# A change to a kernel

A Trainium2 kernel in raw Bass. Each change is traced through the code before it is run; then its result is given, and at the end why.

## The inputs

From the reference program:

~~~python
D_MODEL = 1024
BATCH = 1
SEQ = 512
DEPTH = 1
C_CONV = 512
CONV_WIDTH = 31
RW_HEADS = 8
RW_HEAD_DIM = 64
RW_WIDTH = RW_HEADS * RW_HEAD_DIM
LORA_W = 32
LORA_A = 32
LORA_G = 96
N_BRANCH = 2
PK_HEADS = 8
PK_DIM = 256
PK_HALF = PK_DIM // 2
N_KEYS = 128
N_EXPERTS = N_KEYS * N_KEYS
PK_TOPK = 16
EXPERT_BLOCK = 128
NORM_EPS = 1e-6
LN_EPS = 1e-5
GN_EPS = 64e-5
COL_CONV = 2 * C_CONV
COL_RKV = 3 * RW_WIDTH
COL_LORA = LORA_W + LORA_A + LORA_G
COL_GATE = N_BRANCH * D_MODEL
D_IN = COL_CONV + COL_RKV + COL_LORA + COL_GATE
kernel_name = 'hybrid_conv_rwkv7_peer_block'
_drawn_inputs = setup_inputs
def setup_inputs(seed: int = 0) -> dict:
    key = jax.random.key(seed)
    ks = jax.random.split(key, 40)
    f32 = jnp.float32
    L = DEPTH
    def nrm(k, shape, std):
        return jax.random.normal(k, shape, f32) * std
    def ones_noise(k, shape, base=1.0):
        return base + 0.05 * jax.random.normal(k, shape, f32)
    return {
        'x': jax.random.normal(ks[0], (BATCH, SEQ, D_MODEL), f32),
        'norm_mix_g': ones_noise(ks[1], (L, D_MODEL)),
        'w_in': nrm(ks[2], (L, D_MODEL, D_IN), D_MODEL ** -0.5),
        'conv_dw': nrm(ks[3], (L, CONV_WIDTH, C_CONV), CONV_WIDTH ** -0.5),
        'conv_dw_b': nrm(ks[4], (L, C_CONV), 0.02),
        'conv_ln_g': ones_noise(ks[5], (L, C_CONV)),
        'conv_ln_b': nrm(ks[6], (L, C_CONV), 0.02),
        'conv_pw': nrm(ks[7], (L, C_CONV, D_MODEL), C_CONV ** -0.5),
        'conv_pw_b': nrm(ks[8], (L, D_MODEL), 0.02),
        'rw_mu': jax.random.uniform(ks[9], (L, COL_RKV + COL_LORA), f32),
        'rw_w0': jax.random.uniform(ks[10], (L, RW_WIDTH), f32, -5.0, -1.0),
        'rw_w2': nrm(ks[11], (L, LORA_W, RW_WIDTH), 0.3 * LORA_W ** -0.5),
        'rw_a0': nrm(ks[12], (L, RW_WIDTH), 0.1),
        'rw_a2': nrm(ks[13], (L, LORA_A, RW_WIDTH), LORA_A ** -0.5),
        'rw_g2': nrm(ks[14], (L, LORA_G, RW_WIDTH), LORA_G ** -0.5),
        'rw_k_k': ones_noise(ks[15], (L, RW_WIDTH), 0.85),
        'rw_k_a': ones_noise(ks[16], (L, RW_WIDTH)),
        'rw_r_k': nrm(ks[17], (L, RW_HEADS, RW_HEAD_DIM), 0.1),
        'rw_gn_g': ones_noise(ks[18], (L, RW_WIDTH)),
        'rw_gn_b': nrm(ks[19], (L, RW_WIDTH), 0.02),
        'rw_w_o': nrm(ks[20], (L, RW_WIDTH, D_MODEL), RW_WIDTH ** -0.5),
        'w_out': nrm(ks[21], (L, D_MODEL, D_MODEL), D_MODEL ** -0.5),
        'norm_ffn_g': ones_noise(ks[22], (L, D_MODEL)),
        'peer_wq': nrm(ks[23], (L, D_MODEL, PK_HEADS * PK_DIM), D_MODEL ** -0.5),
        'peer_keys': nrm(ks[24], (L, PK_HEADS, 2, N_KEYS, PK_HALF), PK_HALF ** -0.5),
        'peer_u': nrm(ks[25], (L, N_EXPERTS, D_MODEL), D_MODEL ** -0.5),
        'peer_v': nrm(ks[26], (L, N_EXPERTS, D_MODEL), 0.25),
        'norm_f_g': ones_noise(ks[27], (D_MODEL,)),
    }
def setup_inputs(seed=0):
    import zlib
    import numpy as np
    out = dict(_drawn_inputs(seed))
    spreads = {}
    factors = {'conv_dw_b': 3.136,
     'conv_ln_b': 4.842,
     'conv_pw_b': 3.677,
     'rw_w2': 5.589,
     'rw_a0': 3.529,
     'rw_k_k': 12.095,
     'rw_gn_g': 3.119,
     'rw_gn_b': 15.329,
     'conv_ln_g': 3.101,
     'norm_ffn_g': 3.207}
    for name, (base, spread) in spreads.items():
        noise = np.random.default_rng([zlib.crc32(name.encode()), seed]).standard_normal(out[name].shape)
        drawn = base * np.exp(spread * noise) if base else spread * noise
        out[name] = __import__('jax').numpy.asarray(drawn.astype(out[name].dtype))
    for name, factor in factors.items():
        out[name] = (out[name] * factor).astype(out[name].dtype)
    return out
~~~

## The kernel

This version passes the check below. Parts that the changes do not touch are left out, as marked.

~~~python
from contextlib import ExitStack
import numpy as np
import concourse.bass as bass
from concourse import mybir
F32 = mybir.dt.float32
F32R = mybir.dt.float32r
U32 = mybir.dt.uint32
U16 = mybir.dt.uint16
ALU = mybir.AluOpType
ACT = mybir.ActivationFunctionType
AX = mybir.AxisListType
P = 128
D, T = 1024, 512
DC = D // P
CB = 512 // P
TAPS = 31
HEADS, HD = 8, 64
CHUNK = 64
TT = T // P
LW, LA, LG = 32, 32, 96
PKH, TOPK, NK = 8, 16, 128
NORM_EPS, LN_EPS, GN_EPS = 1e-6, 1e-5, 64e-5
C_ID, C_M1024, C_M512, C_HEAD1, C_CENTER, C_IOTA = range(6)
# ... lines 24 to 40 left out
G = 4
PRE = 2
NG = NK // G
DT = TT - 1
TD = DT * P
T_W = 32
NTB = TD // T_W
WI = TD // (2 * T_W)
NPRE = PRE * NG
PRE_W = 4 * WI
PRE_T = NPRE - PRE_W
# ... lines 52 to 58 stand in the diff
    def at(name, kb, shape, dt=F32):
        return nc.alloc_sbuf_tensor_at(name, shape, dt, offset=16512 + int(kb * KB))
    cst = at("cst", 0, [P, NCONST, P])
    sml = at("sml", 3, [P, NSMALL, HD])
    sel = at("sel", 5.5, [P, CB, HEADS])
    omka = at("omka", 5.625, [P, CB])
    omu = at("omu", 5.6875, [P, 14])
    rst = at("rst", 6, [P, T])
    vec = at("vec", 8, [P, NVEC])
    h = at("h", 12, [P, DC, T])
# ... lines 69 to 141 left out
    keys = at("keys", 48, [P, 2 * PKH, NK])
    tv = at("tv", 56, [P, TT, 2, PKH, TOPK])
    ti = at("ti", 60, [P, TT, 2, PKH, TOPK], U32)
    scr = at("scr", 64, [P, TT, NK])
# ... lines 146 to 150 left out
    cand = at("cand", 125, [P, PKH, TOPK, TOPK])
    cscr = at("cscr", 133, [P, 2, TOPK * TOPK])
    oneh = at("oneh", 157, [P, 2, TOPK, TOPK, PKH], U16)
    best = at("best", 181, [P, TT, PKH, TOPK])
    ci = at("ci", 167, [P, TT, PKH, TOPK], U32)
    c1 = at("c1", 169, [P, 2, P], U32)
    cw = at("cw", 170, [P, 2, TOPK, PKH], U16)
    iow = at("iow", 170.5, [P, TOPK, PKH], U16)
    tiw = at("tiw", 171, [P, 2, TOPK, PKH], U16)
# ... lines 160 to 169 stand in the diff
    vraw = at("vraw", 44, [P, G, D])
    vH = at("vH", 60, [P, G, D], F32R)
    vL = at("vL", 76, [P, G, D], F32R)
    ge = at("ge", 183, [P, 2, TD])
    aH = at("aH", 125, [P, G, TD], F32R)
# ... lines 175 to 181 stand in the diff
    identr = at("identr", 11, [P, P], F32R)
    ring = [at(f"ring{k}", o, [P, D]) for k, o in enumerate(RING)]
    spd = at("spd", 186.25, [P, SR])
    spg = at("spg", 186.3125, [P, SR])
    spa = at("spa", 186.375, [P, SR])
    ssq = at("ssq", 186.5, [P, TT])
    rtok = at("rtok", 11.5, [P, TT])
    rsf = at("rsf", 186.5625, [P, TT])
    gfb = at("gfb", 36, [P, D])
    yo = at("yo", 12, [P, TT, D])
    sqj = at("sqj", 28, [P, D])
    def C(i):
        return cst[:, i, :]
# ... lines 195 to 197 left out
    def bc1(a, n):
        return a.unsqueeze(2).broadcast_to([P, a.shape[1], n, a.shape[2]])
    def bc2(a, n):
        return a.unsqueeze(3).broadcast_to([P, a.shape[1], a.shape[2], n])
    def bc(col, n):
        return col.unsqueeze(2).broadcast_to([P, col.shape[1], n])
    def small(i):
        return sml[:, i, :].unsqueeze(1).unsqueeze(1).broadcast_to([P, 2, CB, HD])
# ... lines 206 to 234 left out
    with ExitStack() as ctx:
        def sem(name):
            return ctx.enter_context(nc.semaphore(name))
        units = [ctx.enter_context(nc.psum_tensor(f"unit{i}", [P, 2, 512], F32)) for i in range(4)]
        bank = [units[i // 2][:, i % 2, :] for i in range(8)]
        filled = [sem(f"bank{i}_filled") for i in range(8)]
        taken = [sem(f"bank{i}_taken") for i in range(8)]
        turn = {}
        fills, takes = [0] * 8, [0] * 8
        s_cst, s_lora, s_small, s_keys = (sem(n) for n in
                                          ["cst_loaded", "lora_loaded", "small_loaded", "keys_loaded"])
        s_x = [sem(f"x{i}_loaded") for i in range(4)]
        s_first, inverse4, rs_spread = sem("first_loaded"), sem("inverse4"), sem("rs_spread")
        sum_grown = sem("sum_grown")
# ... lines 249 to 255 stand in the diff
        zero_ready, idle_ready = sem("zero_ready"), sem("idle_ready")
        lerp_part, lora_part, lora_ready = (sem(n) for n in [
            "lerp_part", "lora_part", "lora_ready"])
        kk_squared, kk_root, knorm_ready = sem("kk_squared"), sem("kk_root"), sem("knorm_ready")
        cum_ready, exps_ready, affine_ready, rr_ready = (sem(n) for n in [
            "cum_ready", "exps_ready", "affine_ready", "rr_ready"])
        rk_ready, feats_ready, bonus_ready = (sem(n) for n in [
            "rk_ready", "feats_ready", "bonus_ready"])
        masked = sem("masked")
        ysq_ready, gdev_ready, o_high, o_ready = (sem(n) for n in ["ysq_ready", "gdev_ready", "o_high", "o_ready"])
        conv_out, cy_sq, cdev_ready, cy_scaled, cy_act, cy_swish, cy_high, cy_ready = (sem(n) for n in [
            "conv_out", "cy_sq", "cdev_ready", "cy_scaled", "cy_act", "cy_swish", "cy_high", "cy_ready"])
        gate_stored = [sem(f"gate{i}_stored") for i in range(2)]
# ... lines 269 to 276 stand in the diff
        wst_stored = [sem(f"wst{i}_stored") for i in range(2)]
        u_loaded = [sem(f"u{i}_loaded") for i in range(G)]
        v_loaded = [sem(f"v{i}_loaded") for i in range(G)]
        wg_loaded = [sem(f"wg{i}_loaded") for i in range(2)]
        uh_ready, ul_ready, scores_done, gelu_ready = (sem(n) for n in [
            "uh_ready", "ul_ready", "scores_done", "gelu_ready"])
        act_ready, ah_ready, al_ready = sem("act_ready"), sem("ah_ready"), sem("al_ready")
        vh_ready, unit_done, acc_begun, tile_done = (sem(n) for n in [
            "vh_ready", "unit_done", "acc_begun", "tile_done"])
# ... lines 286 to 295 left out
        def wait_low(eng, q, g):
            mine = [x for x in range(G) if (x in POOL_V) == (g in POOL_V)]
            eng.wait_ge(vl_pool if g in POOL_V else vl_dve, len(mine) * q + mine.index(g) + 1)
        def wait_filled(eng, name):
            eng.wait_ge(filled[turn[name][0]], turn[name][1])
        def wait_taken(eng, name):
            eng.wait_ge(taken[turn[name][0]], turn[name][2])
# ... lines 303 to 306 left out
        def ps(name):
            return bank[turn[name][0]]
# ... lines 309 to 311 left out
        def _(pe):
            def begin(name, b):
# ... lines 314 to 318 left out
                return bank[b]
# ... lines 320 to 356 left out
            def mean_square(name, b, total, nth):
                o = begin(name, b)
                pe.wait_ge(sum_grown, (nth + 1) * DC)
                mm(o[:, :], C(C_M1024), total[:, :]).then_inc(filled[b], 1)
            def piece(n, k0, k1):
                o = begin(f"w{n}", 6 + n % 2) if k0 == 0 else bank[6 + n % 2]
# ... lines 363 to 372 left out
            def idle(count, n):
                for _ in range(count):
                    mm(bank[7][:, 0:n], zeros[:, 0:P], zeros[:, 0:n])
# ... lines 376 to 380 left out
            for t in range(TT):
                last = mm(o[:, t:t + 1], rs[:, tile(t)], C(C_M1024)[:, 0:1], t == 0, t == TT - 1)
# ... lines 383 to 385 left out
            for t in range(TT):
                last = mm(bank[3][:, tile(t)], root4[:, t:t + 1].broadcast_to([P, P]), C(C_ID))
# ... lines 388 to 414 left out
            def to_channels(o, col):
                for i in range(CB):
                    for q in range(2):
                        hd = q * CB + i
                        last = mm(o[half(q), i * P:(i + 1) * P], col[:, hd:hd + 1].broadcast_to([P, HD]), C(C_ID))
# ... lines 420 to 432 left out
            def products(t, which):
# ... lines 434 to 444 left out
                if which == 2:
                    for k in range(2):
                        last = mm(u[:, k, 256:512], C(C_HEAD1), pk[:, 2 * k:2 * k + 2, :])
                    last.then_inc(fill_sem(f"rk{t}"), 1)
            def token_major(t):
                pe.wait_ge(feats_ready, t + 1)
                for parts in ((("nktT", nkt), ("vT", v_in[:, :, tile(t)])), (("beT", be), ("keT", ke))):
                    u = begin_unit(*[f"{name}{t}" for name, _ in parts])
                    for k, (name, src) in enumerate(parts):
                        for i in range(CB):
                            last = pe.transpose(u[:, k, i * P:(i + 1) * P], src[:, i, :], C(C_ID))
# ... lines 456 to 585 left out
            def centre(t):
                u = begin_unit(f"gc{t}")
                wait_taken(pe, f"SR{t}")
                mm(u[:, 0, :], C(C_CENTER), yt[:, :, tile(t)]).then_inc(fill_sem(f"gc{t}"), 1)
# ... lines 590 to 602 left out
            def conv_mean():
                u = begin_unit("cmean")
                pe.wait_ge(conv_out, CB)
                for i in range(CB):
                    last = mm(u[:, 0, :], C(C_M512), cy[:, i, :], i == 0, i == CB - 1)
                last.then_inc(fill_sem("cmean"), 1)
            def conv_square(n, k0, k1):
                u = begin_unit("cvar")
                def one(t, i):
                    pe.wait_ge(cy_sq, i + 1)
                    last = mm(u[:, 0, t:t + 1], csq[:, i, tile(t)], C(C_M512)[:, 0:1],
# ... lines 614 to 617 left out
            def conv_back():
                u = begin_unit("cdev")
                pe.wait_ge(cdev_ready, 1)
                for t in range(TT):
                    last = mm(u[:, 0, tile(t)], cdev[:, t:t + 1].broadcast_to([P, P]), C(C_ID))
# ... lines 623 to 763 left out
            for t in range(TT):
                last = mm(o[:, t:t + 1], rs2[:, tile(t)], C(C_ID)[:, 0:1], t == 0, t == TT - 1)
# ... lines 766 to 768 left out
            for k in range(2):
                o = begin(f"ht{k}", 6 + k)
                for c in range(DC // 2):
                    src = slice(c * P, (c + 1) * P)
                    mm(o[:, src], h2H[:, 4 * k + c, TD:], identr[:, :], c == 0, False)
                    last = mm(o[:, src], h2L[:, 4 * k + c, TD:], identr[:, :], False, c == DC // 2 - 1)
                last.then_inc(fill_sem(f"ht{k}"), 1)
            for k in range(2):
                o = begin(f"xs{k}", 3 * k)
                for c in range(DC // 2):
                    last = pe.transpose(o[:, c * P:(c + 1) * P], x1[:, 4 * k + c, TD:], C(C_ID))
                last.then_inc(fill_sem(f"xs{k}"), 1)
            def scores(n, s, quarter=None):
                for k in range(3 * DC) if quarter is None else range(6 * quarter, 6 * quarter + 6):
# ... lines 783 to 785 left out
                    if k == 2 * DC:
                        pe.wait_ge(ul_ready, n + 1)
# ... lines 788 to 790 left out
                    last = mm(bank[4 + s][:, 0:TD], u[:, s, c, :], x[:, c, 0:TD], k == 0, k == 3 * DC - 1)
# ... lines 792 to 795 left out
            with pe.Fori(0, PRE_T // 4 - 1) as i:
                for j in range(4):
                    scores(4 * i + j, j % 2)
            def across(name, b, src):
                o = begin(name, b)
                for t in range(DT):
                    last = pe.transpose(o[:, tile(t)], src(t), C(C_ID))
                last.then_inc(fill_sem(name), 1)
            pe.sem_inc(wmm_done, 4)
            scores(PRE_T - 4, 0)
            scores(PRE_T - 3, 1)
            scores(PRE_T - 2, 0)
            pe.wait_ge(ee_ready, 1)
            across("gtT", 2, lambda t: best[:, t].rearrange("p a b -> p (a b)"))
            pe.wait_ge(ee_picked, TT)
            across("e2T", 1, lambda t: ee[:, t, 1, :])
            across("e1T", 0, lambda t: ee[:, t, 0, :])
            scores(PRE_T - 1, 1)
            for b in range(8):
                pe.wait_ge(taken[b], takes[b])
            with pe.Fori(0, WI) as i:
# ... lines 817 to 823 stand in the diff
                        for k in range(4):
                            last = mm(o[:, k * P:(k + 1) * P], oh2[:, b, k, :], rh[:, b, k, :])
                        last.then_inc(wmm_done, 1)
                        scores(PRE_T + 4 * i + j, j % 2, b)
            pe.wait_ge(wst_ready, 2 + 16 * WI)
            for t in range(DT):
                for c in range(DC):
                    last = pe.matmul(acc[t][:, c // 4, (c % 4) * P:(c % 4 + 1) * P], x1[:, c, tile(t)], C(C_ID),
                                     start=c % 4 == 0, stop=False, is_transpose=True, skip_group_check=True)
            last.then_inc(acc_begun, 1)
            pe.sem_inc(unit_done, G)
            def unit(q, g, final=False):
                pe.wait_ge(al_ready, G * q + g + 3)
# ... lines 837 to 845 left out
            def group(q, more):
                for g in range(G):
                    unit(q, g, not more and g == G - 1)
                    if more and g % 2:
                        scores(NPRE + 2 * (q + 1) + g // 2, g // 2)
            scores(NPRE, 0)
            scores(NPRE + 1, 1)
            with pe.Fori(0, NG // 2 - 1) as i:
                group(2 * i, True)
                group(2 * i + 1, True)
            group(NG - 2, True)
            group(NG - 1, False)
        @block.sync
        def _(sp):
# ... lines 860 to 874 left out
            with sp.Fori(1, NW // WRAW) as i:
                for s in range(WRAW):
                    sp.wait_ge(wl_ready, WRAW * i + s - WRAW + 1)
                    sp.dma_start(wraw[:, s, :, :], wall[bass.ds(WRAW * i + s, 1)].rearrange(
                        "o p c n -> p (o c) n")).then_inc(w_loaded[s], 16)
            def load_u(row, slot):
                src = uT[row] if isinstance(row, int) else uT[bass.ds(row, 1)].rearrange("o p c n -> p (o c) n")
                sp.dma_start(uraw[:, slot, :, :], src).then_inc(u_loaded[slot], 16)
            def pre_row(i, j):
                return 2 * G * i + G * (j // 2) + j % 2
# ... lines 885 to 892 stand in the diff
                sp.wait_ge(gelu_ready, n + 3)
                dst = g_dram[n] if isinstance(n, int) else g_dram[bass.ds(n, 1)].rearrange("n p t -> p (n t)")
                sp.dma_start(dst, ge[:, s, :]).then_inc(g_stored[s], 16)
            wait_filled(sp, f"wo{DC - 1}")
            for j in range(4):
                load_u(pre_row(0, j), j)
            with sp.Fori(0, PRE_T // 4) as i:
                for j in range(4):
                    sp.wait_ge(ul_ready, 4 * i + j + 1)
# ... lines 902 to 904 left out
            for g in range(G):
                load_v(0, g)
            def beside_w(i, last):
                for j in range(4):
                    n = PRE_T + 4 * i + j
                    sp.wait_ge(ul_ready, n + 1)
                    load_u(G * (j // 2) + PRE + j % 2 if last else pre_row(PRE_T // 4 + i + 1, j), j)
                    if last and j == 3:
                        first_wg()
                    if j % 2:
# ... lines 915 to 929 stand in the diff
                beside_w(i, False)
            beside_w(WI - 1, True)
            for i in range(2):
                sp.wait_ge(wst_stored[i], 16 * NTB // 2)
                sp.wait_ge(g_stored[i], 16 * NPRE // 2)
            load_wg(1, 1)
            def group_loads(q, par, more):
                if more:
                    for s in range(2):
                        sp.wait_ge(ul_ready, NPRE + 2 * q + s + 1)
                        load_u(G * (q + 2) + PRE + s, 2 * par + s)
                for g in range(G):
                    if g == G - 1 and more:
                        sp.wait_ge(act_ready, G * q + 2 * G)
                        load_wg(q + 2, par)
                    wait_low(sp, q, g)
                    load_v(q + 1, g)
            with sp.Fori(0, NG // 2 - 1) as i:
                group_loads(2 * i, 0, True)
                group_loads(2 * i + 1, 1, True)
            group_loads(NG - 2, 0, False)
            sp.wait_ge(scores_done, NK)
# ... lines 952 to 958 left out
        def _(act):
            def fn(out, in_, f, **kw):
                return act.activation(out, in_, f, **kw)
# ... lines 962 to 969 left out
            def split_h(n):
# ... lines 971 to 975 left out
                fn(wH[:, n % WSPL, :, :], wraw[:, n % WRAW, :, :], ACT.Copy).then_inc(wh_ready, 1)
# ... lines 977 to 983 left out
            fn(wloH[:, :, :], wlo[:, :, :], ACT.Copy).then_inc(wloh_ready, 1)
# ... lines 985 to 989 left out
            for c in range(DC):
                act.wait_ge(h_new, c + 1)
                fn(hH[:, c, :], h[:, c, :], ACT.Copy).then_inc(h_high, 1)
            for name, dst, n, col in (("lora_a", lwa, LW + LA, 12), ("lora_b", lgs, LG, 13)):
                wait_filled(act, name)
                fn(dst[0:n, :], ps(name)[0:n, :], ACT.Copy, scale=omu[0:n, col:col + 1]).then_inc(lora_part, 1)
# ... lines 996 to 999 left out
            def decay_and_a(t):
# ... lines 1001 to 1008 left out
                for i in range(CB):
                    fn(kn[:, i, :], k_in[:, i, tile(t)], ACT.Copy, scale=vc("kk", i))
# ... lines 1011 to 1014 left out
            def r_scaled(t):
                if t:
                    wait_filled(act, f"rk{t - 1}")
                for i in range(CB):
                    last = fn(pk[:, i, :], r_in[:, i, tile(t)], ACT.Copy, scale=vc("rk", i))
# ... lines 1020 to 1025 left out
            for n in range(W_CONV):
                wait_filled(act, f"w{n}")
                dst = {"k": k_in, "r": r_in, "v": v_in}[KRV[n // CB]]
                fn(dst[:, n % CB, :], ps(f"w{n}")[:, :], ACT.Copy, scale=omu[:, n:n + 1]).then_inc(lerp_part, 1)
# ... lines 1030 to 1056 left out
            def token_copies(t):
                s = t % 2
                for k, (name, dst) in enumerate((("nktT", nm[s][:, :, 0:HD]), ("vT", v_tok[s][:, :, :]),
                                                 ("beT", bm[s][:, :, 0:HD]), ("keT", ke_tok[s][:, :, :]))):
                    wait_filled(act, f"{name}{t}")
                    fn(heads(dst), pu(f"{name}{t}")[:, k % 2, :].rearrange("p (c q n) -> p q c n", q=2, n=HD),
                       ACT.Copy).then_inc(take_sem(f"{name}{t}"), 1)
            def value_copies(a, b):
                for k, t in enumerate((a, b)):
                    wait_filled(act, f"MV{t}")
                    fn(nm[t % 2][:, :, HD:], pu(f"MV{t}")[:, k, :].rearrange("p (c n) -> p c n", n=HD),
                       ACT.Copy).then_inc(take_sem(f"MV{t}"), 1)
            def inverse_copies(lv, a, b):
                for i, t in enumerate((a, b)):
                    for k, (name, dst) in enumerate((("N", nn), ("NT", nt))):
# ... lines 1072 to 1075 left out
                        fn(dst[t % 2][:, :, :].rearrange("p (q c) n -> p q (c n)", q=2),
                           pu(f"{name}{lv}_{t}")[:, :, cols:cols + 256], ACT.Copy).then_inc(
                               take_sem(f"{name}{lv}_{t}"), 1)
            def solved_copy(t):
                wait_filled(act, f"WS{t}")
                fn(ws[t % 2][:, :, :].rearrange("p a b -> p (a b)"), pu(f"WS{t}")[:, :, :].rearrange("p a b -> p (a b)"),
                   ACT.Copy).then_inc(take_sem(f"WS{t}"), 1)
            def input_copies(t):
                wait_filled(act, f"Y{t}")
                fn(bst[t % 2][:, :, :, :].rearrange("p a b c -> p a (b c)"), pu(f"B{t}")[:, :, 0:256],
                   ACT.Copy).then_inc(take_sem(f"B{t}"), 1)
                wait_taken(act, f"rk{t}")
                fn(by_chunk(yt, t), pu(f"Y{t}")[:, :, 256:].rearrange("p q (c n) -> p q c n", n=CHUNK),
                   ACT.Copy).then_inc(take_sem(f"Y{t}"), 1)
# ... lines 1090 to 1094 left out
            def centred(t):
# ... lines 1096 to 1098 left out
                src = pu(f"gc{t}")[:, 0, :].rearrange("p (c n) -> p c n", n=P)
                fn(gsq[:, :, :], src, ACT.Square).then_inc(ysq_ready, 1)
                fn(yt[:, :, tile(t)], src, ACT.Copy).then_inc(take_sem(f"gc{t}"), 1)
# ... lines 1102 to 1105 left out
            def o_split(t):
                wait_taken(act, f"gg{t}")
                fn(oH[:, :, tile(t)], yt[:, :, tile(t)], ACT.Copy).then_inc(o_high, 1)
# ... lines 1109 to 1190 left out
            for i in range(CB):
                act.wait_ge(cy_swish, i + 1)
                fn(cyH[:, i, :], cy[:, i, :], ACT.Copy).then_inc(cy_high, 1)
# ... lines 1194 to 1196 left out
            for d in range(DC):
# ... lines 1198 to 1200 left out
                fn(mixH[:, d, :], mm_[:, d % 2, :], ACT.Copy).then_inc(mix_high, 1)
            for d in range(DC):
# ... lines 1203 to 1205 left out
                fn(xgH[:, d, :], x1[:, d, :], ACT.Copy, scale=vc("gffn", d)).then_inc(xg_high, 1)
# ... lines 1207 to 1209 left out
            fn(identr[:, :], C(C_ID), ACT.Copy).then_inc(ident_ready, 1)
            for m in range(2 * PKH):
# ... lines 1212 to 1214 left out
                fn(qt[:, m % 2, :], ps(f"q{m}")[:, :], ACT.Copy).then_inc(take_sem(f"q{m}"), 1)
# ... lines 1216 to 1219 left out
                elif 2 <= m < DC + 2:
                    act.wait_ge(h_new, DC + m - 1)
                    fn(h2H[:, m - 2, :], h2f[:, m - 2, :], ACT.Copy).then_inc(h_high, 1)
                if m == 2 * PKH - 2:
                    act.wait_ge(wl_ready, NW)
                    act.wait_ge(u_loaded[0], 16)
                    fn(uH[:, 0, :, :], uraw[:, 0, :, :], ACT.Copy).then_inc(uh_ready, 1)
            wait_filled(act, "rt")
            fn(rtok[:, :], ps("rt")[:, 0:TT], ACT.Copy).then_inc(take_sem("rt"), 1)
            for name, dst in (("ht", h2T), ("xs", accs)):
                for k in range(2):
                    wait_filled(act, f"{name}{k}")
                    fn(dst[:, k * 512:(k + 1) * 512], ps(f"{name}{k}")[:, :], ACT.Copy).then_inc(
                        take_sem(f"{name}{k}"), 1)
            def u_high(n, lap, slot):
                act.wait_ge(u_loaded[slot], 16 * lap + 16)
                if not (isinstance(n, int) and n < 2):
                    act.wait_ge(scores_done, n - 1)
                fn(uH[:, slot % 2, :, :], uraw[:, slot, :, :], ACT.Copy).then_inc(uh_ready, 1)
            def gelu(n, s):
                act.wait_ge(scores_done, n + 1)
                fn(ge[:, s, :], bank[4 + s][:, 0:TD], ACT.Gelu).then_inc(gelu_ready, 1)
            def ahead(n0, i, j):
                u_high(n0 + 4 * i + j + 1, n0 // 4 + i + (j + 1) // 4, (j + 1) % 4)
            act.sem_inc(gelu_ready, 2)
# ... lines 1245 to 1254 left out
            with act.Fori(1, PRE_T // 4 - 1) as i:
# ... lines 1256 to 1258 left out
            def across_copy(j, name):
                wait_filled(act, name)
                fn(et[:, j, :], ps(name)[:, 0:TD], ACT.Copy).then_inc(take_sem(name), 1)
            last = PRE_T // 4 - 1
            before_gelu(last, 0)
            act.wait_ge(best_sub, 1)
            for t in range(TT):
                last_exp = fn(best[:, t], best[:, t], ACT.Exp, scale=rtok[:, t:t + 1])
            last_exp.then_inc(best_exp, 1)
            gelu(4 * last, 0)
            before_gelu(last, 1)
            gelu(4 * last + 1, 1)
            before_gelu(last, 2)
            gelu(4 * last + 2, 0)
            before_gelu(last, 3)
            across_copy(2, "gtT")
            across_copy(1, "e2T")
            gelu(4 * last + 3, 1)
            act.sem_inc(wst_ready, 2)
            def w_batches(i, j):
# ... lines 1279 to 1286 stand in the diff
                        act.wait_ge(wst_stored[j // 2], 16 * i)
                    w_batches(i, j)
                    ahead(PRE_T, i, j + 1)
                    act.wait_ge(g_stored[j % 2], 16 * (PRE_T // 2 + 2 * i + j // 2))
                    gelu(PRE_T + 4 * i + j, j % 2)
            ahead(PRE_T, 0, 0)
            beside_w(0, True)
            with act.Fori(1, WI) as i:
                beside_w(i, False)
            def a_high(q, g):
                act.wait_ge(act_ready, G * q + g + 1 + G)
                act.wait_ge(unit_done, G * q + g + 1)
                fn(aH[:, g, :], af[:, g % 2, :], ACT.Copy).then_inc(ah_ready, 1)
            def v_high(q, g):
                act.wait_ge(v_loaded[g], 16 * q + 16)
                act.wait_ge(unit_done, G * q + g + 1)
                fn(vH[:, g, :], vraw[:, g, :], ACT.Copy).then_inc(vh_ready, 1)
            def own_gelu(q, s):
                act.wait_ge(act_ready, G * q + s + 3)
                gelu(NPRE + 2 * q + s, s)
# ... lines 1307 to 1309 left out
            for s in range(2):
                act.wait_ge(g_stored[s], 16 * NPRE // 2)
            def step(i, par, more):
                q = 2 * i + par
                lap, base = NPRE // 4 + i + par, 2 * (1 - par)
# ... lines 1315 to 1318 left out
                if more:
                    u_high(NPRE + 2 * (q + 1), lap, base)
                if par:
# ... lines 1322 to 1325 left out
                if more:
                    u_high(NPRE + 2 * (q + 1) + 1, lap, base + 1)
                a_high(q, 3)
                v_high(q, 3)
            with act.Fori(0, NG // 2 - 1) as i:
                step(i, 0, True)
                step(i, 1, True)
            step(NG // 2 - 1, 0, True)
            step(NG // 2 - 1, 1, False)
            def square_sum(n, t, src):
                if n:
                    act.wait_ge(squared, n)
                fn(sqj[:, :], src, ACT.Square, accum_out=ssq[:, t:t + 1]).then_inc(squared, 1)
# ... lines 1339 to 1346 left out
        def _(dve):
            count = [0]
            def tick(ins):
                count[0] += 1
                ins.then_inc(dve_order, 1)
                return count[0]
            def after(mark=None):
                dve.wait_ge(dve_order, mark or count[0])
            tt, tsc, stt = dve.tensor_tensor, dve.tensor_scalar, dve.scalar_tensor_tensor
# ... lines 1356 to 1379 left out
            tick(tsc(omka[:, :], vc("ka", 0, CB), -1.0, 1.0, ALU.mult, ALU.add))
            tick(tsc(omu[:, :], vc("mu", 0, 14), -1.0, 1.0, ALU.mult, ALU.add))
# ... lines 1382 to 1384 left out
            for c in range(DC + 1):
                if c < DC:
                    stt(h[:, c, :], xin[:, c, :], vc("gmix", c), bank[3][:, :], ALU.mult, ALU.mult).then_inc(h_new, 1)
# ... lines 1388 to 1412 left out
            def features_b(t, beside=None):
# ... lines 1414 to 1430 left out
                ends = pend[:, t].unsqueeze(3).broadcast_to([P, CB, 2, CHUNK])
# ... lines 1432 to 1440 left out
            for n in range(W_CONV):
# ... lines 1442 to 1444 left out
                if n == 4:
                    wait_filled(dve, "knorm")
                    tsc(flat(knorm[:, :, :]), pu("knorm")[:, 0, 0:TT * HEADS], 1e-24, None, ALU.max).then_inc(
# ... lines 1448 to 1460 left out
            def taps(k):
                for i, j in tap_order[done_taps[0]:done_taps[0] + k]:
                    done_taps[0] += 1
                    if j == 0:
                        wait_taken(dve, f"w{W_CONV + 2 * i + 1}")
                        ins = tsc(cy[:, i, :], glu[:, i, 0:T], vc("dw", i * TAPS), vc("dwb", i), ALU.mult, ALU.add)
                    else:
                        after(last_tap[i])
                        ins = stt(cy[:, i, :], glu[:, i, j:j + T], vc("dw", i * TAPS + j), cy[:, i, :],
                                  ALU.mult, ALU.add)
                    if j < TAPS - 1:
                        last_tap[i] = tick(ins)
                    else:
                        ins.then_inc(conv_out, 1)
# ... lines 1475 to 1516 left out
            def ends_diagonal(t):
                wait_filled(dve, f"NT4_{t}")
                return tick(tt(trans[t % 2][:, :, :, :], small(S_ID),
                               pend[:, t].rearrange("p c q -> p q c").unsqueeze(3).broadcast_to([P, 2, CB, HD]),
                               ALU.mult))
            def transfers(t, mark):
                src = pu(f"at{t}")[:, :, :].rearrange("p q (c n) -> p q c n", n=P)
                wait_filled(dve, f"rt{t}")
                after(mark)
                tt(trans[t % 2][:, :, :, :], src[:, :, :, 0:HD], trans[t % 2][:, :, :, :], ALU.add).then_inc(
                    take_sem(f"at{t}"), 1)
                tt(by_chunk(r_in, t), src[:, :, :, HD:], by_chunk(r_in, t), ALU.add).then_inc(take_sem(f"rt{t}"), 1)
# ... lines 1529 to 1536 left out
            def state_added(t):
                wait_filled(dve, f"SR{t}")
                wait_taken(dve, f"Y{t}")
                if t:
                    dst, src = yt[:, :, tile(t)], pu(f"SR{t}")[:, 0, :].rearrange("p (c n) -> p c n", n=P)
                else:
                    dst = yt[:, :, CHUNK:P]
                    src = pu(f"SR{t}")[:, 0, :].rearrange("p (c n) -> p c n", n=P)[:, :, CHUNK:]
                tt(dst, src, dst, ALU.add).then_inc(take_sem(f"SR{t}"), 1)
# ... lines 1546 to 1548 left out
            def group_out(t):
                wait_taken(dve, f"gc{t}")
                wait_filled(dve, f"gr{t}")
                for i in range(CB):
                    ins = stt(yt[:, i, tile(t)], yt[:, i, tile(t)], vc("gng", i), pu(f"gr{t}")[:, 0, i * P:(i + 1) * P],
                              ALU.mult, ALU.mult)
                ins.then_inc(take_sem(f"gr{t}"), 1)
# ... lines 1556 to 1723 left out
            for m in range(2 * PKH):
# ... lines 1725 to 1728 left out
                S = [ps(f"sc{m}")[:, t * P:(t + 1) * P] for t in range(TT)]
# ... lines 1730 to 1734 left out
                for t in range(TT):
                    tick(dve.max_index(ti[:, t, half, hd, 0:8], v8[t], S[t]))
                    ins = dve.match_replace(scr[:, t, :], v8[t], S[t], -3.0e38)
                    if t < TT - 1:
                        tick(ins)
                ins.then_inc(take_sem(f"sc{m}"), 1)
# ... lines 1741 to 1749 left out
            def gates_below_best():
                tick(dve.tensor_copy(gsum[:, :, :], best[:, :, :, 0]))
                after()
                tt(rows, rows, bc(flat_sum, TOPK), ALU.subtract).then_inc(best_sub, 1)
            def gates_divided():
                dve.wait_ge(best_exp, 1)
# ... lines 1756 to 1762 left out
            tick(dve.tensor_copy(iow[:, :, :], bc(C(C_IOTA)[:, 0:TOPK], PKH)))
            for t in range(TT):
# ... lines 1765 to 1780 left out
                tick(tsc(c1[:, 0, :], cflat, 4, None, ALU.logical_shift_right))
                tick(tsc(c1[:, 1, :], cflat, TOPK - 1, None, ALU.bitwise_and))
# ... lines 1783 to 1788 left out
                for j in range(2):
                    tick(tt(oneh[:, j], cw[:, j, :, :].unsqueeze(1).broadcast_to([P, TOPK, TOPK, PKH]),
                            bc1(iow[:, :, :], TOPK), ALU.is_equal))
# ... lines 1792 to 1804 left out
                    if j == 0:
                        tick(picked)
                picked.then_inc(ee_picked, 1)
                after()
                dve.wait_ge(ee_picked, t + 1)
            stt(idx[:, :], ee[:, DT, 0, :], float(NK), ee[:, DT, 1, :], ALU.mult, ALU.add).then_inc(idx_ready, 1)
            def u_low(n, slot):
                dve.wait_ge(uh_ready, n + 1)
                tt(uL[:, slot % 2, :, :], uraw[:, slot, :, :], uH[:, slot % 2, :, :], ALU.subtract).then_inc(
# ... lines 1814 to 1821 stand in the diff
                for j in range(4):
                    for b in range(4):
# ... lines 1824 to 1836 stand in the diff
                    dve.wait_ge(wg_loaded[par], 32 * i + (32 if par else 64))
                if g >= PRE:
# ... lines 1839 to 1846 stand in the diff
            def v_low(q, g):
                if g in POOL_V:
                    return
                dve.wait_ge(vh_ready, G * q + g + 1)
                tt(vL[:, g, :], vraw[:, g, :], vH[:, g, :], ALU.subtract).then_inc(vl_dve, 1)
            def dot(i, k):
                dve.wait_ge(row_loaded[k], 32 * i + 16)
                stt(ring[k][:, :], ring[k][:, :], 1.0, h2T[:, :], ALU.mult, ALU.mult,
                    accum_out=spd[:, k:k + 1]).then_inc(row_used, 1)
            def gate(i):
                dve.wait_ge(sp_gelu, i + 1)
                tt(spa[:, :], spg[:, :], best[:, DT].rearrange("p a b -> p (a b)")[:, bass.ds(SR * i, SR)],
                   ALU.mult).then_inc(sp_gated, 1)
            def add_row(i, k):
                dve.wait_ge(row_loaded[k], 32 * i + 32)
                if k == 0:
                    dve.wait_ge(sp_gated, i + 1)
                dve.wait_ge(row_used, 2 * SR * i + SR + k)
                stt(accs[:, :], ring[k][:, :], spa[:, k:k + 1], accs[:, :], ALU.mult, ALU.add).then_inc(row_used, 1)
            dve.wait_ge(ee_ready, 1)
            wait_taken(dve, "ht1")
# ... lines 1868 to 1873 stand in the diff
                base = 2 * (1 - par)
                def row(k):
                    if par == 0:
                        dot(i, k)
                    else:
                        add_row(i, k)
                weigh(i, par, 0)
                v_low(q, 0)
                a_low(q, 0)
                if not par:
                    row(0)
                weigh(i, par, 1)
                if not par:
# ... lines 1887 to 1889 left out
                if par:
# ... lines 1891 to 1894 left out
                weigh(i, par, 2)
                row(3)
                a_low(q, 2)
                if more:
                    u_low(NPRE + 2 * (q + 1), base)
# ... lines 1900 to 1902 left out
                weigh(i, par, 3)
                row(6)
                a_low(q, 3)
                if more:
                    u_low(NPRE + 2 * (q + 1) + 1, base + 1)
                v_low(q, 3)
                row(7)
            with dve.Fori(0, NG // 2 - 1) as i:
                step(i, 0, True)
                step(i, 1, True)
            step(NG // 2 - 1, 0, True)
            step(NG // 2 - 1, 1, False)
            dve.wait_ge(gf_loaded, 16)
            for n, t in enumerate((DT, *range(DT))):
# ... lines 1917 to 1919 left out
                src = accs[:, :] if t == DT else acc[t][:, :, :].rearrange("p a b -> p (a b)")
                for cols in parts(t):
                    stt(yo[:, t, cols], src[:, cols], rsf[:, t:t + 1], gfb[:, cols], ALU.mult, ALU.mult).then_inc(
                        y_ready, 1)
        @block.gpsimd
        def _(pool):
# ... lines 1926 to 1964 left out
            def u_low(n, slot):
                pool.wait_ge(uh_ready, n + 1)
                pool.tensor_tensor(uL[:, slot % 2, :, :], uraw[:, slot, :, :], uH[:, slot % 2, :, :],
                                   ALU.subtract).then_inc(ul_ready, 1)
            def fetch(n):
                i, half, k = n // (2 * SR), n // SR % 2, n % SR
                if n >= SR:
                    pool.wait_ge(row_used, n - SR + 1)
                pool.indirect_dma_start(
                    out=ring[k][:, :], out_offset=None, in_=(u_tab, v_tab)[half],
                    in_offset=bass.IndirectOffsetOnAxis(ap=idx[:, SR * i + k:SR * i + k + 1], axis=0)
                ).then_inc(row_loaded[k], 16)
# ... lines 1977 to 2002 stand in the diff
            pool.wait_ge(acc_begun, 1)
            for n in range(2, 6):
                fetch(n)
            for i in range(2):
                pool.wait_ge(wst_stored[i], 16 * NTB // 2)
            for n in range(6, SR):
                fetch(n)
            for q in range(NG):
                for part in range(2):
                    if 2 * part + 1 in POOL_V:
                        v_low(q, 2 * part + 1)
                    if q + 1 < NG:
                        for k in range(SR // 2):
                            fetch(SR * (q + 1) + SR // 2 * part + k)
def constants():
# ... lines 2018 to 2023 left out
    c[C_IOTA] = j + 0 * i
# ... lines 2025 to 2037 left out
    reset = np.broadcast_to((np.arange(T) % CHUNK != 0).astype(np.float32), (P, T))
# ... lines 2039 to 2041 left out
def kernel(x, norm_mix_g, w_in, conv_dw, conv_dw_b, conv_ln_g, conv_ln_b, conv_pw, conv_pw_b,
# ... lines 2043 to 2075 left out
    arrays = {
# ... lines 2077 to 2084 left out
        "w2a2": np.concatenate([np.asarray(rw_w2)[0], np.asarray(rw_a2)[0]], 0),
        "g2": np.asarray(rw_g2)[0],
        "keysT": np.asarray(peer_keys)[0].reshape(2 * PKH, NK, P).transpose(2, 0, 1),
        "uT": np.asarray(peer_u)[0].reshape(NK, NK, DC, P).transpose(0, 3, 2, 1),
        "u_tab": np.asarray(peer_u)[0],
        "v_tab": np.asarray(peer_v)[0],
        "gfrow": np.broadcast_to(np.asarray(norm_f_g), (P, D)),
    }
    nc = bacc.Bacc("TRN2", target_bir_lowering=False, num_devices=1)
    args = {}
# ... lines 2095 to 2101 stand in the diff
    build(nc, **args)
    r = run_bass_kernel_spmd(nc, [arrays], core_ids=[0])
    return r.results[0]["y"].reshape(1, T, D)
~~~

## The check

Each version is built for the chip and then run in the instruction-level simulator with its race detector on. The run must end, and the outputs must be finite and agree with the reference within bounds. A version can fail by a data race, a semaphore race, a deadlock, NaN or inf, wrong values, a read of memory that it has not written, or a refusal by the build. The simulator fills memory that was never written with NaN and refuses most reads of bytes that still belong to an earlier tile.

## Change 1, to the kernel above

~~~diff
--- before.py
+++ after.py
@@ -52,7 +52,6 @@
 SR = 8
 RING = (169, 173, 191, 195, 199, 203, 149, 153)
 POOL_V = ()
-POOL_HOT = 2
 KB = 1024
 def build(nc, xT, consts, smalls, sels, reset, vecs, wlora, wall, w2a2, g2, keysT, uT, u_tab, v_tab, gfrow,
           w_dram, g_dram, gate_dram, y):
@@ -160,10 +159,9 @@
     ee = at("ee", 172, [P, TT, 2, P])
     gsum = at("gsum", 186, [P, TT, PKH])
     et = at("et", 76, [P, 3, TD])
-    e2s = at("e2s", 186.75, [P, 2 * T_W])
     oh2 = at("oh2", 60, [P, 4, 4, P])
     rh = at("rh", 68, [P, 4, 4, P])
-    wst = at("wst", 125, [P, 2, NK, T_W])
+    wst = at("wst", 125, [P, 2, NG, T_W, G])
     uraw = at("uraw", 12, [P, G, DC, P])
     uH = at("uH", 28, [P, 2, DC, P], F32R)
     uL = at("uL", 36, [P, 2, DC, P], F32R)
@@ -175,7 +173,7 @@
     aL = at("aL", 131, [P, G, TD], F32R)
     gl = at("gl", 137, [P, 2, PRE, TD])
     af = at("af", 3, [P, 2, TD])
-    wg = at("wg", 157, [P, 2, NTB, G, T_W])
+    wg = at("wg", 157, [P, 2, TD, G])
     h2T = at("h2T", 187, [P, D])
     accs = at("accs", 177, [P, D])
     idx = at("idx", 9, [P, P], U32)
@@ -249,7 +247,7 @@
         w_loaded = [sem(f"w{i}_loaded") for i in range(WRAW)]
         wh_ready, wl_ready = sem("wh_ready"), sem("wl_ready")
         wloh_ready, wlol_ready = sem("wloh_ready"), sem("wlol_ready")
-        dve_order, pool_order = sem("dve_order"), sem("pool_order")
+        dve_order = sem("dve_order")
         h_new, h_high, h_split = sem("h_new"), sem("h_high"), sem("h_split")
         sq_ready = sem("sq_ready")
         xg_high, xg_split = sem("xg_high"), sem("xg_split")
@@ -269,8 +267,7 @@
         gate_loaded = [sem(f"gate{i}_loaded") for i in range(2)]
         mixed, mix_high = sem("mixed"), sem("mix_high")
         mix_ready, xr_loaded = sem("mix_ready"), sem("xr_loaded")
-        best_sub, best_exp, oh2_ready, batch_begun = (sem(n) for n in [
-            "best_sub", "best_exp", "oh2_ready", "batch_begun"])
+        best_sub, best_exp = sem("best_sub"), sem("best_exp")
         g_stored = [sem(f"g{i}_stored") for i in range(2)]
         ee_picked, ee_ready = sem("ee_picked"), sem("ee_ready")
         rh_ready, wmm_done, wst_ready = sem("rh_ready"), sem("wmm_done"), sem("wst_ready")
@@ -817,7 +814,6 @@
                 for j in range(4):
                     for b in range(4):
                         batch = 16 * i + 4 * j + b
-                        pe.wait_ge(oh2_ready, batch + 1)
                         pe.wait_ge(rh_ready, batch + 1)
                         pe.wait_ge(wst_ready, batch + 1)
                         o = bank[6 + b % 2]
@@ -885,8 +881,8 @@
             def load_v(q, g):
                 sp.dma_start(vraw[:, g, :], v_tab[bass.ds((G * q + g) * P, P), :]).then_inc(v_loaded[g], 16)
             def load_wg(q, par):
-                sp.dma_start(wg[:, par], w_dram[:, :, bass.ds(q * G, G), :].rearrange("b p e t -> p b e t")
-                             ).then_inc(wg_loaded[par], 16)
+                src = w_dram[q] if isinstance(q, int) else w_dram[bass.ds(q, 1)].rearrange("q p t e -> p (q t) e")
+                sp.dma_start(wg[:, par], src).then_inc(wg_loaded[par], 16)
                 sp.dma_start(gl[:, par], g_dram[bass.ds(q * PRE, PRE)].rearrange("n p t -> p n t")
                              ).then_inc(wg_loaded[par], 16)
             def store_g(n, s):
@@ -915,15 +911,15 @@
                         sp.wait_ge(wst_ready, 2 + 16 * i + 8 * (j // 2) + 8)
                         b = j // 2
                         if last:
-                            sp.dma_start(wg[:, 0, NTB - 2 + b], wst[:, b, 0:G, :]).then_inc(wg_loaded[0], 16)
-                        sp.dma_start(w_dram[bass.ds(2 * i + b, 1)].rearrange("b p e t -> p (b e) t"),
-                                     wst[:, b, :, :]).then_inc(wst_stored[b], 16)
+                            sp.dma_start(wg[:, 0, T_W * (NTB - 2 + b):T_W * (NTB - 1 + b), :], wst[:, b, 0]
+                                         ).then_inc(wg_loaded[0], 16)
+                        sp.dma_start(w_dram[:, :, bass.ds(2 * T_W * i + T_W * b, T_W), :].rearrange(
+                            "q p t e -> p q t e"), wst[:, b]).then_inc(wst_stored[b], 16)
                     store_g(n, j % 2)
             def first_wg():
                 for i in range(2):
                     sp.wait_ge(wst_stored[i], 16 * (NTB // 2 - 1))
-                sp.dma_start(wg[:, 0, 0:NTB - 2], w_dram[0:NTB - 2, :, 0:G, :].rearrange("b p e t -> p b e t")
-                             ).then_inc(wg_loaded[0], 16)
+                sp.dma_start(wg[:, 0, 0:T_W * (NTB - 2), :], w_dram[0, :, 0:T_W * (NTB - 2), :]).then_inc(wg_loaded[0], 16)
                 sp.wait_ge(wst_stored[0], 16 * NTB // 2)
                 sp.dma_start(gl[:, 0], g_dram[0:PRE].rearrange("n p t -> p n t")).then_inc(wg_loaded[0], 16)
             with sp.Fori(0, WI - 1) as i:
@@ -1279,8 +1275,8 @@
                 for b in range(4):
                     act.wait_ge(wmm_done, 4 + 16 * i + 4 * j + b + 1)
                     o = 4 * (4 * (j % 2) + b)
-                    fn(wst[:, j // 2, :, o:o + 4].rearrange("p e t -> p t e"),
-                       bank[6 + b % 2][:, :].rearrange("p (t e) -> p t e", t=4), ACT.Copy).then_inc(wst_ready, 1)
+                    fn(wst[:, j // 2, :, o:o + 4, :].rearrange("p q t e -> p t q e"),
+                       bank[6 + b % 2][:, :].rearrange("p (t q e) -> p t q e", t=4, e=G), ACT.Copy).then_inc(wst_ready, 1)
             def beside_w(i, first):
                 for j in range(4):
                     if not first and j % 2 == 0:
@@ -1814,8 +1810,6 @@
                     ul_ready, 1)
             wait_filled(dve, "e1T")
             dve.tensor_copy(et[:, 0, :], ps("e1T")[:, 0:TD]).then_inc(take_sem("e1T"), 1)
-            dve.wait_ge(ul_ready, PRE_T)
-            u_low(PRE_T, 0)
             for name in ("e1T", "e2T", "gtT"):
                 wait_taken(dve, name)
             with dve.Fori(0, WI) as i:
@@ -1824,13 +1818,10 @@
                         dve.wait_ge(wmm_done, 16 * i + 4 * j + b + 1)
                         for k in range(4):
                             tok = bass.ds(2 * T_W * i + 16 * j + 4 * b + k, 1)
-                            ins = tsc(rh[:, b, k, :], C(C_IOTA), et[:, 0, tok], et[:, 2, tok],
-                                      ALU.is_equal, ALU.mult)
-                            if k >= POOL_HOT:
-                                ins = tsc(oh2[:, b, k, :], C(C_IOTA), et[:, 1, tok], None, ALU.is_equal)
-                        ins.then_inc(rh_ready, 1)
-                        if b == 2:
-                            u_low(PRE_T + 4 * i + j + 1, (j + 1) % 4)
+                            tsc(rh[:, b, k, :], C(C_IOTA), et[:, 0, tok], et[:, 2, tok], ALU.is_equal, ALU.mult)
+                        four = et[:, 1, bass.ds(2 * T_W * i + 16 * j + 4 * b, 4)]
+                        tt(oh2[:, b, :, :], C(C_IOTA).unsqueeze(1).broadcast_to([P, 4, P]),
+                           four.unsqueeze(2).broadcast_to([P, 4, P]), ALU.is_equal).then_inc(rh_ready, 1)
             def weigh(i, par, g):
                 q = 2 * i + par
                 if g == 0:
@@ -1839,8 +1830,7 @@
                     dve.wait_ge(gelu_ready, NPRE + 2 * q + g - PRE + 3)
                 dve.wait_ge(al_ready, G * q + g + 1)
                 src = gl[:, par, g, :] if g < PRE else ge[:, g - PRE, :]
-                tt(af[:, g % 2, :].rearrange("p (b t) -> p b t", t=T_W), src.rearrange("p (b t) -> p b t", t=T_W),
-                   wg[:, par, :, g, :], ALU.mult).then_inc(act_ready, 1)
+                tt(af[:, g % 2, :], src, wg[:, par, :, g], ALU.mult).then_inc(act_ready, 1)
             def a_low(q, g):
                 dve.wait_ge(ah_ready, G * q + g + 1)
                 tt(aL[:, g, :], af[:, g % 2, :], aH[:, g, :], ALU.subtract).then_inc(al_ready, 1)
@@ -1868,6 +1858,7 @@
             wait_taken(dve, "xs1")
             dve.sem_inc(act_ready, G)
             dve.sem_inc(al_ready, 2)
+            dve.wait_ge(ul_ready, NPRE + 1)
             u_low(NPRE + 1, 1)
             def step(i, par, more):
                 q = 2 * i + par
@@ -1977,26 +1968,15 @@
             with pool.Fori(0, PRE_T // 4) as i:
                 for j in range(4):
                     u_low(4 * i + j, j)
-            wait_taken(pool, "e2T")
+            u_low(PRE_T, 0)
             pool.wait_ge(idx_ready, 1)
-            def hots(i):
-                pool.tensor_copy(e2s[:, :], et[:, 1, bass.ds(2 * T_W * i, 2 * T_W)]).then_inc(pool_order, 1)
-                pool.wait_ge(pool_order, i + 1)
+            wait_filled(pool, "e1T")
+            wait_filled(pool, "e2T")
+            fetch(0)
+            fetch(1)
+            with pool.Fori(0, WI) as i:
                 for j in range(4):
-                    for b in range(4):
-                        pool.wait_ge(wmm_done, 16 * i + 4 * j + b + 1)
-                        pool.sem_inc(batch_begun, 1)
-                        for k in range(POOL_HOT):
-                            tok = 16 * j + 4 * b + k
-                            ins = pool.tensor_scalar(oh2[:, b, k, :], C(C_IOTA), e2s[:, tok:tok + 1], None,
-                                                     ALU.is_equal)
-                        ins.then_inc(oh2_ready, 1)
-                pool.wait_ge(oh2_ready, 16 * i + 16)
-            for n in range(2):
-                hots(n)
-                fetch(n)
-            with pool.Fori(2, WI) as i:
-                hots(i)
+                    u_low(PRE_T + 4 * i + j + 1, (j + 1) % 4)
             def v_low(q, g):
                 pool.wait_ge(vh_ready, G * q + g + 1)
                 pool.tensor_tensor(vL[:, g, :], vraw[:, g, :], vH[:, g, :], ALU.subtract).then_inc(vl_pool, 1)
@@ -2095,7 +2075,7 @@
     for name, a in arrays.items():
         arrays[name] = a = np.ascontiguousarray(a)
         args[name] = nc.dram_tensor(name, a.shape, mybir.dt.from_np(a.dtype), kind="ExternalInput").ap()
-    args["w_dram"] = nc.dram_tensor("w_dram", (NTB, P, NK, T_W), F32, kind="Internal").ap()
+    args["w_dram"] = nc.dram_tensor("w_dram", (NG, P, TD, G), F32, kind="Internal").ap()
     args["g_dram"] = nc.dram_tensor("g_dram", (NPRE, P, TD), F32, kind="Internal").ap()
     args["gate_dram"] = nc.dram_tensor("gate_dram", (2 * DC, P, T), F32, kind="Internal").ap()
     args["y"] = nc.dram_tensor("y", (TT, P, D), F32, kind="ExternalOutput").ap()
~~~

### Trace

1. Hunks in order.
- `POOL_HOT` is removed.
- `e2s` is removed; `wst` becomes `[P, 2, NG, T_W, G]`.
- `wg` becomes `[P, 2, TD, G]`.
- `pool_order`, `oh2_ready` and `batch_begun` are removed.
- PE drops its wait on `oh2_ready`.
- SP: `load_wg`, the two `wst` stores and `first_wg` are re-indexed.
- ACT: the `wst` copy out of banks 6 and 7 is re-indexed.
- DVE: `u_low(PRE_T, 0)` and the `u_low` inside the W loop are dropped; all of `oh2` is now built by one `tt`.
- DVE: `weigh` is flattened; a `ul_ready` wait is added before `u_low(NPRE + 1, 1)`.
- Pool: `hots` goes; `u_low` for PRE_T and later arrives; `fetch(0)` and `fetch(1)` move earlier.
- `w_dram` becomes `(NG, P, TD, G)`.

2. Sizes. TD=384, T_W=32, NTB=12, WI=6, NG=32, NPRE=64, PRE_W=24, PRE_T=40. `wst` is 2·32·32·4·4 = 32768 bytes, 125 to 157 KiB, as before. `wg` is 2·384·4·4 = 12288 bytes, 157 to 169. `w_dram` has 32·128·384·4 elements, the same total. No footprint moves.

3. Layout from PE to `wst`. Batch b writes `o[:, k*P:(k+1)*P]`, so a column is k·128 + e1, and partition is e2. ACT reads it as `"p (t q e) -> p t q e"` with t=4, e=4, q=32, so e1 = 4q+e. The destination `wst[:, j // 2, :, o:o + 4, :]` is [P,32,4,4], permuted to [P,4,32,4]. Shapes match. Steps are 4, 128, 1: three free dims, which fits the four-dim operand the Trainium skill describes in "SBUF — State Buffer". o runs 0,4,8,12 for even j and 16 to 28 for odd j, so all 32 tokens are covered.

4. Store. i=0,b=0 writes tokens 0..31, b=1 32..63; i=3 writes 192..255; i=5 writes 320..351 and 352..383. Source `wst[:, b]` is [P,32,32,4], and the destination permuted to p q t e is the same. The inner run is 128 elements, 512 bytes; 4096 runs over 16 engines is far below the descriptor limit. Do the two stores, possibly in flight together, touch the same bytes? Token ranges are disjoint within every q and p row, although their overall spans now interleave. No byte is shared.

5. Loads. `load_wg(q)` reads [P,384,4] for one q; the dynamic form folds a size-one q into t. `first_wg` reads tokens 0..319 after `wst_stored[i] >= 80`. For b=0 store 5 is already issued: could its increments fill in for store 4? ACT waited for 16·5 on `wst_stored[0]` before refilling that buffer, and store 5 follows that fill through `wst_ready`, so store 4 had landed. For b=1 only five stores exist at that point. The direct pieces go to `wg` tokens 320:352 (b=0) and 352:384 (b=1), from `wst[:, b, 0]`, [P,32,4]. The four transfers bring `wg_loaded[0]` to 64, matching the `64` in DVE's wait; later laps add 32.

6. Overlap of `gl[:, 0]` (137 to 140) with `wst` buffer 0 (125 to 141). The full store is covered by `wst_stored[0] >= 96`. The direct copy may still be reading, but q=0 occupies only 125 to 125.5 KiB. It does not meet `gl`. `aH` at 125 is written after `weigh`, which waits on all 64. `gl[:, 1]` and `load_wg(1, 1)` follow both full stored counts.

7. `weigh`: `src` [P,384] times `wg[:, par, :, g]` [P,384] with step 4. Group q, element g is block 4q+g, as the store placed it. Both are token ordered. The multiply is legal on VectorE with both inputs in SBUF.

8. One-hots. `four` is et row 1, four tokens from 64i+16j+4b, the last being 380..383. Broadcast to [P,4,128], compared with iota broadcast over k, it gives `oh2[b,k,n] = (n == e2)`. `C_IOTA` holds j along the free dim. All old k values are covered. `rh` is still written per k. The single increment sits on the last DVE instruction of the batch; VectorE is a strict FIFO, so the four `tsc` writes precede it.

9. Reuse of oh2/rh. `wmm_done` starts at 4. Batch 0 waits 1; batch 4 waits 5, so batch 0 is read; batch 50 waits 51, so batches through 46 are done; batch 95 waits 96, so batch 91 is done. PE waits `rh_ready` batch+1, which now covers both operands, so removing `oh2_ready` loses nothing. DVE's reads of `et` follow the three `wait_taken` lines.

10. The `ul_ready` chain. Pool does n=0..39, then 40, then 40+4i+j+1: 41 at the first trip, 53..56 at i=3, 61..64 at i=5. The total is 65. DVE waits `ul_ready >= NPRE + 1` = 65 before n=65. No number is produced twice or skipped, and the handover is ordered. Slot (j+1)%4 gives 1 for n=41 and 0 for n=64. Is `uL` free? `uh_ready` n+1 follows `scores_done >= n-1`, so scores n-2 has finished. SP reloads `uraw` only after `ul_ready` n+1. Pool's operands stay on the same partitions, so the warning about Q7 cores being unordered does not bite, and each core's in-order work keeps completions monotone.

11. Cycle check. Pool's u_low(40) needs ACT's u_high(40), which needs scores 38; ACT's visible order puts `before_gelu(last, 3)` before the across copies. Part of `before_gelu` is left out. Pool then waits `idx_ready` and e1T/e2T, which PE issues before scores(39) and which need DVE's picks, not u_low(40). scores(40) needs 41, already given. u_high(64) needs scores 62, whose uL Pool made earlier. The loop is not closed.

12. The earlier fetches are the riskiest. ring0 is 169 to 173 KiB and ring1 is 173 to 177; `ee` is 172 to 176, and `c1`, `cw`, `iow`, `tiw` also lie inside ring0. Can the gather overwrite `ee` while it is live? PE reads it in e2T and e1T; `wait_filled(pool, "e1T")` and the e2T line follow the last transposes. DVE's last reader is the `idx` instruction, and `idx_ready` rises on its completion, after all picks in FIFO order. `idx` itself is ready then. Fetches 2 to 5 still follow `acc_begun`, and 6 and 7 (149, 153, inside `wst`) both `wst_stored` waits. Buffers in the left-out declarations cannot be checked.

13. Removed names. No printed line after the change uses `pool_order`, `oh2_ready`, `batch_begun` or `e2s`; Pool's lines 1926 to 1964 are unseen. Unsqueezing a slice at a register offset is an ordinary access pattern with a zero step.

14. Weighing. No fault was found. The riskiest new access is `fetch(0)`/`fetch(1)` over `ee`, closed by the `idx_ready` and `wait_filled` e1T/e2T waits. The remaining doubt is the interleaved DRAM stores, disjoint in bytes, and unseen lines. The forecast is that the version passes.

Verdict before the run: it passes the check (chance of passing: 84 in 100).

### Result

The version passed the check. It also gave the right result on a Trainium2 chip.

## Why change 1 passed

A near version failed with a data race:

~~~text
RaceCondition: Single-core race (core 0)
WRITE(ring0_187) without proper synchronization with prior op READ(ee_165) which is PE instruction #4749, but this WRITE is only synchronized with PE instructions through #4742. The current op is SDMA packets on SWDGE queue 0 (qPoolDynamic) engines 0,1,2,3,4,5,6,7,8,9,10,11,12,13,14,15 (#34 on engine 0).
Prior Instruction I-4818 :  PE Matmult wait:S[bank0_taken]>=61 out=[dt.float32@unit0_set:[[1024, 128], [1, 128]]] in=[dt.float32@cst_49_set:[[768, 128], [1, 128]], dt.float32@ee_165_set:[[1024, 128], [1, 128]]] start_tensor_calc=True stop_tensor_calc=True is_transpose=True tile_size=(128, 128) tile_position=(0, 0) 
[cut]
~~~

From that version to this one:

~~~diff
--- before.py
+++ after.py
@@ -248,5 +248,5 @@
         wh_ready, wl_ready = sem("wh_ready"), sem("wl_ready")
         wloh_ready, wlol_ready = sem("wloh_ready"), sem("wlol_ready")
-        dve_order, pool_order = sem("dve_order"), sem("pool_order")
+        dve_order = sem("dve_order")
         h_new, h_high, h_split = sem("h_new"), sem("h_high"), sem("h_split")
         sq_ready = sem("sq_ready")
@@ -1971,4 +1971,6 @@
             u_low(PRE_T, 0)
             pool.wait_ge(idx_ready, 1)
+            wait_filled(pool, "e1T")
+            wait_filled(pool, "e2T")
             fetch(0)
             fetch(1)
~~~

The easiest place to break is `fetch(0)`. `ring0` covers 169 to 173 KiB and `ee` 172 to 176, so the gather overwrites `ee[:, 0]`; `ring1`, 173 to 177, covers the rest. PE still has to transpose `ee` in `across("e2T", 1, ...)` and `across("e1T", 0, ...)`.

`idx_ready` does not order those reads. PE waits for `ee_picked`, and DVE computes `idx` after the same picks, so the `idx` instruction and the transposes are siblings. The near version had only `pool.wait_ge(idx_ready, 1)` before the fetches. Its message names the pair: `WRITE(ring0_187)` against `READ(ee_165)`, a PE transpose waiting on `bank0_taken`. That is e1T, likely its t=0 read, whose bytes ring0 covers. The write was ordered with PE only through #4742, and the read is #4749.

This version adds `wait_filled(pool, "e1T")` and `wait_filled(pool, "e2T")`. `last.then_inc(fill_sem(name), 1)` raises those counts at each group's final transpose, and the tensor engine page says matmuls complete in program order. In the kernel before the change, `hots(0)` came before `fetch(0)`, and its later `wmm_done` waits needed PE batches issued after e1T.

The rule comes from the code and message: a DMA may overwrite bytes that other engines read only after a wait that follows each of those readers. The DMA page supplies the means: semaphore waits happen on the issuing sequencer.

The trace in hindsight. Step 12 decided it: it found the overlap of ring0 and ring1 with `ee`, and closed the PE readers by the two `wait_filled` lines and DVE's last reader by `idx_ready`. The recount agrees: Pool's `u_low` covers 0 to 64, 65 in all; `wg_loaded[0]` reaches 64; batch 95 waits 96, so batch 91 is done.

The simulator pass settles step 14's doubt about the interleaved `w_dram` stores as far as its race detector goes, and the chip run gave the right result. Step 11 leaned partly on the left-out body of `before_gelu`, and step 13 on unseen Pool lines; the build and the finished run settle both. Step 12 left overlaps with undeclared buffers open; no race was reported there.

To carry over. When a DMA into a buffer that shares bytes with an older one is moved earlier, list every engine that still reads the old bytes and find a wait that follows each one. A semaphore from a sibling consumer of the same data, such as `idx_ready` here, does not cover the others.
